# A change to a kernel

A Trainium2 kernel in Tile for eight cores. Each change is traced through the code before it is run; then its result is given, and at the end why.

## The inputs

From the reference program:

~~~python
D_MODEL = 2048
BATCH = 1
SEQ = 256
DEPTH = 2
N_MIXERS = 2
N_HEADS = 16
HEAD_DIM = D_MODEL // N_HEADS
Q_BLOCK = 128
CONV_WIDTH = 3
D_FF = 4 * D_MODEL
N_MOD = 6
RMS_EPS = 1e-6
FORGET_BIAS_CENTER = 3.0
kernel_name = 'fox_shortconv_hybrid_adaln'
_drawn_inputs = setup_float32
def setup_float32(seed: int = 0) -> dict:
    key = jax.random.key(0)
    ks = jax.random.split(key, 16)
    D = D_MODEL
    n_fox = (DEPTH + 1) // 2
    n_conv = DEPTH // 2
    nrm = lambda k, shape, fan_in, mult=1.0: jax.random.normal(k, shape, jnp.float32) * (mult * fan_in ** -0.5)
    return {
        'x': jax.random.normal(ks[0], (BATCH, SEQ, D), jnp.float32),
        'c': jax.random.normal(ks[1], (BATCH, D), jnp.float32),
        'ada_w': nrm(ks[2], (DEPTH, D, N_MOD * D), D, 0.5),
        'ada_b': 0.01 * jax.random.normal(ks[3], (DEPTH, N_MOD * D), jnp.float32),
        'norm_mix': 1.0 + 0.02 * jax.random.normal(ks[4], (DEPTH, D), jnp.float32),
        'norm_mlp': 1.0 + 0.02 * jax.random.normal(ks[5], (DEPTH, D), jnp.float32),
        'fox_w_in': nrm(ks[6], (n_fox, D, 3 * D + N_HEADS), D),
        'fox_b_f': FORGET_BIAS_CENTER + 0.1 * jax.random.normal(ks[7], (n_fox, N_HEADS), jnp.float32),
        'fox_w_out': nrm(ks[8], (n_fox, D, D), D),
        'conv_w_in': nrm(ks[9], (n_conv, D, 3 * D), D),
        'conv_w': nrm(ks[10], (n_conv, CONV_WIDTH, D), CONV_WIDTH),
        'conv_w_out': nrm(ks[11], (n_conv, D, D), D),
        'mlp_w_up': nrm(ks[12], (DEPTH, D, D_FF), D),
        'mlp_w_down': nrm(ks[13], (DEPTH, D_FF, D), D_FF),
        'final_norm': 1.0 + 0.02 * jax.random.normal(ks[14], (D,), jnp.float32),
    }
def setup_float32(seed=0):
    import zlib
    import numpy as np
    out = dict(_drawn_inputs(seed))
    spreads = {}
    factors = {'norm_mix': 4.547, 'norm_mlp': 4.27, 'fox_b_f': 64.0, 'final_norm': 7.657}
    for name, (base, spread) in spreads.items():
        noise = np.random.default_rng([zlib.crc32(name.encode()), seed]).standard_normal(out[name].shape)
        drawn = base * np.exp(spread * noise) if base else spread * noise
        out[name] = __import__('jax').numpy.asarray(drawn.astype(out[name].dtype))
    for name, factor in factors.items():
        out[name] = (out[name] * factor).astype(out[name].dtype)
    return out
def setup_inputs():
    return {k: jnp.asarray(v).astype(jnp.bfloat16) for k, v in setup_float32(0).items()}
~~~

## The kernel

This version passes the check below. Parts that the changes do not touch are left out, as marked.

~~~python
from concourse import mybir
import concourse.bass as bass
from concourse.masks import make_identity
from concourse.libnrt import PhysicalAddress, logical_to_physical_core_id, get_dma_mask_from_physical
# ... lines 5 to 10 stand in the diff
GROUPS = [list(range(8))]
D = 2048
TH = 128
NH = 2
EPS = 1e-6
NEG = -1e30
RING = 16
DEPTH_Q = 4
FU = False
F0B = False
F1B = False
F2B = False
FY = False
def input_shard_spec():
    eight = ("core_a", "core_b", "hbm")
    return {
        "norm_mix": (None, eight),
        "norm_mlp": (None, eight),
        "final_norm": (eight,),
        "conv_w": (None, None, eight),
        "fox_w_out": (None, None, eight),
        "conv_w_out": (None, None, eight),
        "mlp_w_up": (None, None, eight),
        "mlp_w_down": (None, eight, None),
    }
class K:
    pass
def fused_send(tc, cc, sem, src_of, dst_of):
    same = src_of(0) is src_of(1)
    for arm in tc.SwitchCoreId([mybir.EngineType.Pool], n=256):
        me = arm.logical % 8
        base = arm.logical - me
        phys = [logical_to_physical_core_id(base + r, arm.node_id_4, trn_type="TRN2") for r in range(8)]
        mask = min(get_dma_mask_from_physical(arm.pa.phys, p) for p in phys)
        pas = [PhysicalAddress.from_phys(p) for p in phys]
        dst = [bass.Dst(dst_of(me), rid=pas[r].rid, pnc=pas[r].pnc, write_sem=sem.sem) for r in range(8)]
        if same:
            tr = [bass.RemoteDMATransfer(dma_engine_mask=mask, srcs=[src_of(0)], dsts=dst)]
        else:
            tr = [bass.RemoteDMATransfer(dma_engine_mask=mask, srcs=[src_of(r)], dsts=[dst[r]]) for r in range(8)]
        cc.remote_dma_fused(tr)
    return 64
def kernel(tc, ins, outs):
    nc = tc.nc
    out = outs[0]
    nc.scalar.preload_act_table_set("natural_log_exp_and_others")
    from contextlib import ExitStack
    with ExitStack() as es:
        cst = es.enter_context(tc.sbuf_pool(name="cst", bufs=1))
        ring = es.enter_context(tc.sbuf_pool(name="ring", bufs=RING))
        wk = es.enter_context(tc.sbuf_pool(name="wk", bufs=2))
        gp = es.enter_context(tc.sbuf_pool(name="gp", bufs=2))
        pmm = es.enter_context(tc.psum_pool(name="pmm", bufs=4))
        psm = es.enter_context(tc.psum_pool(name="psm", bufs=2))
        pat = es.enter_context(tc.psum_pool(name="pat", bufs=2))
        es.enter_context(tc.manual_schedule(engines={mybir.EngineType.PE, mybir.EngineType.DVE, mybir.EngineType.Activation}))
        def cols(ap2d, off, n):
            return ap2d[:, off:off + n].rearrange("(k p) f -> p k f", p=128)
        def dyn(ap2d, base, n=256):
            return ap2d[:, bass.ds(pid * n + base, n)].rearrange("(k p) f -> p k f", p=128)
        def ada_src(l, c):
            return dyn(ins["ada_w"][l], c * D)
        def up_src(l, j):
            return cols(ins["mlp_w_up"][l], 256 * j, 256)
        def down_src(l, j):
            return ins["mlp_w_down"][l][:, 512 * j:512 * j + 512].rearrange("(k p) f -> p k f", p=128)
        fw = ins["fox_w_in"][0]
        cw = ins["conv_w_in"][0]
        def make_plan(pid):
            A = lambda l, c: (("ada", l, c), ada_src(l, c))
            U = lambda l, j: (("up", l, j), up_src(l, j))
            Dn = lambda l, j: (("down", l, j), down_src(l, j))
            C = lambda i: (("conv", i), dyn(cw, i * D))
            F = lambda i: (("fox", i), dyn(fw, i * D))
            plan = [A(0, 0), A(0, 1), F(0), F(1), F(2), A(0, 2), A(0, 3), (("fox_out",), cols(ins["fox_w_out"][0], 0, 256)), A(0, 4)]
            plan += [U(0, j) for j in range(4)] + [A(0, 5)] + [Dn(0, j) for j in range(4)]
            plan += [A(1, 0), A(1, 1), C(1), C(2), C(0), (("conv_out",), cols(ins["conv_w_out"][0], 0, 256)), A(1, 2), A(1, 3), A(1, 4)]
            plan += [U(1, j) for j in range(4)] + [A(1, 5)] + [Dn(1, j) for j in range(4)]
            return plan
        PRE = ["xt", "xn", "xnT", "hT"]
# ... lines 91 to 101 left out
        def load_next():
            key, src = plan[state.next]
            kt, n = src.shape[1], src.shape[2]
            t = ring.tile([128, kt, n], BF, name="w", tag="w")
# ... lines 106 to 108 left out
            W[key] = t
# ... lines 110 to 114 left out
        def finish(key):
            used.add(key)
            order = PRE + [k for k, _ in plan]
            while state.done < len(order) and order[state.done] in used:
                state.done += 1
            pump()
        vec = cst.tile([48, 128], BF, name="vec")
        nc.vector.memset(vec[:], 0.0)
        ident_f = cst.tile([128, 128], F32, name="ident_f")
        make_identity(nc, ident_f[:])
        ident = cst.tile([128, 128], BF, name="ident")
        nc.vector.tensor_copy(ident[:], ident_f[:])
        ident_h = cst.tile([128, 128], HF, name="ident_h")
        nc.vector.tensor_copy(ident_h[:], ident_f[:])
        gpid = nc.gpsimd.partition_id()
        cvec = cst.tile([16, 128], BF, name="cvec")
        xt = ring.tile([128, NH, D], BF, name="xt", tag="w")
        xn_t = ring.tile([128, NH, D], HF, name="xn", tag="w")
        xnT = ring.tile([128, 16, 256], HF, name="xnT", tag="w")
        hT = ring.tile([128, 16, 256], HF, name="hT", tag="w")
# ... lines 135 to 146 left out
        for l in range(2):
            nc.gpsimd.dma_start(
                out=vec[12 * l:12 + 12 * l, :],
                in_=ins["ada_b"][l].rearrange("(c f) -> c f", f=D)[:, bass.ds(gpid * 256, 256)].rearrange("c (b p) -> c b p", p=128))
        NMIX, NMLP, NFIN, CONVW = 24, 28, 32, 34
        bft = cst.tile([128, 2], BF, name="bft")
        nc.gpsimd.dma_start(out=bft[:], in_=ins["fox_b_f"][:, bass.ds(gpid * 2, 2)].to_broadcast([128, 2]))
        load_next()
        load_next()
        wf = cst.tile([128, 16, 2], BF, name="wf")
        with nc.allow_non_contiguous_dma(reason="two forget columns"):
            nc.sync.dma_start(out=wf[:], in_=dyn(fw, 3 * D, 2))
        load_next()
        xown = cst.tile([128, NH, 256], BF, name="xown")
        nc.sync.dma_start(out=xown[:], in_=xin[:, bass.ds(pid * 256, 256)].rearrange("(h t) f -> t h f", t=128))
        pump()
        ones_f = cst.tile([128, 128], F32, name="ones_f")
        nc.vector.memset(ones_f[:], 1.0)
        ones_b = cst.tile([128, 1], BF, name="ones_b")
        nc.vector.memset(ones_b[:], 1.0)
        eps_t = cst.tile([128, 1], F32, name="eps_t")
        nc.vector.memset(eps_t[:], EPS)
        u0 = cst.tile([128, 256], BF, name="u0")
# ... lines 170 to 172 left out
        u1 = cst.tile([128, 256], BF, name="u1")
# ... lines 174 to 176 left out
        mask_f = cst.tile([128, 128], F32, name="mask_f")
# ... lines 178 to 180 left out
        mask = cst.tile([128, 128], BF, name="mask")
        nc.gpsimd.tensor_copy(mask[:], mask_f[:])
        cu = cst.tile([128, 2, 256 + 2], F32, name="cu")
        nc.gpsimd.memset(cu[:, :, 0:2], 0.0)
        cact = cst.tile([128, 16, 2], BF, name="cact")
        def activate_c():
            pc = psm.tile([128, 16], BF, name="pc", tag="ps")
            nc.tensor.transpose(pc[:], cvec[:], ident[0:16, 0:16])
            cT = cst.tile([128, 16], F32, name="cT")
            nc.vector.tensor_copy(cT[:], pc[:])
            csg = cst.tile([128, 16], F32, name="csg")
            nc.scalar.activation(csg[:], cT[:], ACT.Exp, scale=-1.0)
            nc.vector.tensor_scalar(csg[:], csg[:], 1.0, None, op0=ALU.add)
            nc.vector.reciprocal(csg[:], csg[:])
            nc.vector.tensor_mul(csg[:], csg[:], cT[:])
            nc.vector.tensor_copy(cact[:, :, 0], csg[:])
            nc.vector.tensor_sub(cact[:, :, 1], csg[:], cact[:, :, 0])
        vT = cst.tile([128, 48], F32, name="vT")
        def vectors():
            pv = psm.tile([128, 48], BF, name="pv", tag="ps")
            nc.tensor.transpose(pv[:], vec[:], ident[0:48, 0:48])
            nc.vector.tensor_copy(vT[:], pv[:])
        mods = {}
        def ada(l, c):
            w = W[("ada", l, c)]
            ps = psm.tile([128, 2, 2], F32, name="pada", tag="ps")
            for b in range(2):
                for k in range(16):
                    nc.tensor.matmul(ps[:, b, :], w[:, k, b * 128:(b + 1) * 128], cact[:, k, :],
                                     start=(k == 0), stop=(k == 15))
            m = cst.tile([128, 2], F32, name="mod%d%d" % (l, c))
            nc.vector.tensor_add(m[:], ps[:, :, 0], vT[:, 12 * l + 2 * c:12 * l + 2 * c + 2])
            nc.vector.tensor_add(m[:], ps[:, :, 1], m[:])
            mods[l, c] = m
            finish(("ada", l, c))
        def gain_scale(l, c, row, name):
            a = cst.tile([128, 2], F32, name=name)
            nc.vector.scalar_tensor_tensor(a[:], mods[l, c][:], 1.0, vT[:, row:row + 2], op0=ALU.add, op1=ALU.mult)
            return a
        def exchange(dst, src, pattern, kind, h, fused=False):
            with tc.collective(replica_groups=GROUPS, shared_outs=[dst], sems=1, stream="h%d" % h) as cc:
                (r,) = cc.sems
                if fused and kind == "repeat":
                    if kind == "repeat":
                        inc = fused_send(tc, cc, r, lambda q: src, lambda me: dst[:, me])
                    else:
                        inc = fused_send(tc, cc, r, lambda q: src[:, q, :], lambda me: dst[:, me, :])
                else:
                    inc = cc.remote_dma_broadcast_einops(dst, src, remote_sem=r, **{kind: pattern})
                cc.wait_inc(r, inc, acquire=[dst])
        xinv = {}
        def xstats(h, part=None):
            if part == 1:
                nc.vector.tensor_scalar(xn_t[:, h, :], xt[:, h, :], xinv[h][:], None, op0=ALU.mult)
                return
            ssq = wk.tile([128, 1], F32, name="ssq")
            junk = gp.tile([128, D], BF, name="junk", tag="dsend")
            nc.scalar.activation(junk[:], xt[:, h, :], ACT.Square, accum_out=ssq[:])
            lnv = wk.tile([128, 1], F32, name="lnv")
            nc.scalar.activation(lnv[:], ssq[:], ACT.Ln, bias=eps_t[:], scale=1.0 / D)
            inv = wk.tile([128, 1], F32, name="inv")
            nc.scalar.activation(inv[:], lnv[:], ACT.Exp, scale=-0.5)
            xinv[h] = inv
            if part is None:
                xstats(h, 1)
        def xtrans(h):
            for g in range(2):
                pt = pmm.tile([128, 8, 128], HF, name="pt", tag="mm")
                for k in range(8):
                    nc.tensor.transpose(pt[:, k, :], xn_t[:, h, (8 * g + k) * 128:(8 * g + k + 1) * 128], ident_h[:])
                eng = nc.vector.tensor_copy if g == 0 else nc.scalar.copy
                eng(xnT[:, 8 * g:8 * g + 8, h * TH:(h + 1) * TH], pt[:])
        def hmod(h):
            ts = slice(h * TH, (h + 1) * TH)
            for k in range(16):
                r, b = divmod(k, 2)
                sc, sh0 = ag0[:, r, b:b + 1], ag0[:, r, 2 + b:3 + b]
                if k % 4 == 3:
                    nc.gpsimd.tensor_scalar(hT[:, k, ts], xnT[:, k, ts], sc, sh0, op0=ALU.mult, op1=ALU.add)
                elif k % 2 == 0:
                    nc.vector.tensor_scalar(hT[:, k, ts], xnT[:, k, ts], sc, sh0, op0=ALU.mult, op1=ALU.add)
                else:
                    nc.scalar.activation(hT[:, k, ts], xnT[:, k, ts], ACT.Identity, scale=sc, bias=sh0)
        xres = [None, None]
        def residual():
            pr = pmm.tile([128, 2, 256], BF, name="pr", tag="mm")
            for h in range(NH):
                for b in range(2):
                    nc.tensor.transpose(pr[:, b, h * TH:(h + 1) * TH], xown[:, h, b * 128:(b + 1) * 128], ident[:])
# ... lines 270 to 286 stand in the diff
                nc.vector.tensor_copy(kT[:, :, ts], ps[:])
            if h == 1:
                finish(("fox", i))
        def proj_v(h):
            ts = slice(h * TH, (h + 1) * TH)
            w = W[("fox", 2)]
            ps = pmm.tile([128, 256], F32, name="pvv", tag="mm")
            for k in range(16):
                nc.tensor.matmul(ps[:], hT[:, k, ts], w[:, k, :], start=(k == 0), stop=(k == 15))
            nc.scalar.copy(vv[:, h, :], ps[:])
            if h == 1:
                finish("hT")
                finish(("fox", 2))
        def forget(h):
            ts = slice(h * TH, (h + 1) * TH)
            ps = psm.tile([128, 2], F32, name="pfg", tag="ps")
            for k in range(16):
                nc.tensor.matmul(ps[:], hT[:, k, ts], wf[:, k, :], start=(k == 0), stop=(k == 15))
            z = wk.tile([128, 2], F32, name="z")
            nc.vector.tensor_add(z[:], ps[:], bft[:])
            az = wk.tile([128, 2], F32, name="az")
            nc.scalar.activation(az[:], z[:], ACT.Abs)
            nc.scalar.activation(az[:], az[:], ACT.Exp, scale=-1.0)
            nc.scalar.activation(az[:], az[:], ACT.Ln, bias=1.0)
            lf = wk.tile([128, 2], F32, name="lf")
            nc.vector.scalar_tensor_tensor(lf[:], z[:], 0.0, az[:], op0=ALU.min, op1=ALU.subtract)
            lw = lf[:].rearrange("p (b o) -> p b o", o=1).to_broadcast([128, 2, 128])
            nc.vector.tensor_copy(lfb[:, h, 0], lw)
            nc.vector.tensor_sub(lfb[:, h, 1], lw, lfb[:, h, 0])
        pn_ = {}
        def scores(h):
            nk = (h + 1) * TH
            ts = slice(h * TH, (h + 1) * TH)
            ps = pat.tile([128, 2, 256], F32, name="psc", tag="pa")
            for hd in range(2):
                s = ps[:, hd, 0:nk]
                for e in range(2):
                    nc.tensor.matmul(s, lfb[:, 0, e, hd, :], u0[:, 0:nk], start=(e == 0), stop=False)
                    if h == 1:
                        nc.tensor.matmul(s, lfb[:, 1, e, hd, :], u1[:, 0:nk], start=False, stop=False)
                nc.tensor.matmul(ps[:, hd, ts], ident[:], mask[:], start=False, stop=False)
                nc.tensor.matmul(s, qT[:, hd, ts], kT[:, hd, 0:nk], start=False, stop=True)
            mx = wk.tile([128, 2], F32, name="mx")
            nc.vector.reduce_max(mx[:], ps[:, :, 0:nk], axis=AX.X)
            nc.vector.tensor_scalar(mx[:], mx[:], -1.0, None, op0=ALU.mult)
            pexp = wk.tile([128, 2, 256], HF, name="pexp")
            sm = wk.tile([128, 2], F32, name="sm")
            for hd in range(2):
                nc.scalar.activation(pexp[:, hd, 0:nk], ps[:, hd, 0:nk], ACT.Exp, bias=mx[:, hd:hd + 1],
                                     accum_out=sm[:, hd:hd + 1])
            nc.vector.reciprocal(sm[:], sm[:])
            pn = wk.tile([128, 2, 256], HF, name="pn")
            for hd in range(2):
                nc.vector.tensor_scalar(pn[:, hd, 0:nk], pexp[:, hd, 0:nk], sm[:, hd:hd + 1], None, op0=ALU.mult)
            pn_[h] = pn
        pTs_ = {}
        def ptrans(h):
            pn = pn_[h]
            pT = pat.tile([128, 2, 2, 128], HF, name="pTp", tag="pa")
            pTs = wk.tile([128, 2, 2, 128], HF, name="pTs")
            for hd in range(2):
                for kb in range(h + 1):
                    nc.tensor.transpose(pT[:, hd, kb, :], pn[:, hd, kb * TH:(kb + 1) * TH], ident_h[:])
            nc.vector.tensor_copy(pTs[:, :, 0:h + 1, :], pT[:, :, 0:h + 1, :])
            pTs_[h] = pTs
        def pv_send(h, fused):
            pTs = pTs_[h]
            po = pat.tile([128, 2, TH], F32, name="po", tag="pa")
            for hd in range(2):
                for kb in range(h + 1):
                    nc.tensor.matmul(po[:, hd, :], vv[:, kb, hd * 128:(hd + 1) * 128], pTs[:, hd, kb, :],
                                     start=(kb == 0), stop=(kb == h))
            o = gp.tile([128, 2, TH], HF, name="osend", tag="osend")
            nc.vector.tensor_copy(o[:], po[:])
# ... lines 361 to 394 stand in the diff
            nc.vector.tensor_scalar(dg[:], ident_f[:], inv[:], None, op0=ALU.mult)
            return dg
        def inv_bcast(dg):
            ps = psm.tile([128, 128], F32, name="pib", tag="ps")
            nc.tensor.matmul(ps[:], ones_f[:], dg[:], start=True, stop=True)
            ib = wk.tile([128, 128], F32, name="ib")
            nc.scalar.copy(ib[:], ps[:])
            return ib
        def mixer_out(key, src, gate, h, l):
            w = W[key]
            ps = pmm.tile([128, 2, TH], F32, name="pwo", tag="mm")
            xn = cst.tile([128, 2, TH], F32, name="xmid%d_%d" % (l, h), tag="xmid%d" % h)
            for b in range(2):
                for k in range(16):
                    nc.tensor.matmul(ps[:, b, :], w[:, k, b * 128:(b + 1) * 128], src[:, k // 2, k % 2, :], start=(k == 0), stop=(k == 15))
            for b in range(2):
                nc.vector.scalar_tensor_tensor(xn[:, b, :], ps[:, b, :], gate[:, b:b + 1], xres[h][:, b, :],
                                               op0=ALU.mult, op1=ALU.add)
# ... lines 413 to 452 stand in the diff
            return rg
        def reduce(l, h, rg, gate):
            ps = pmm.tile([128, 2, TH], F32, name="prd", tag="mm")
            for r in range(8):
                nc.tensor.matmul(ps[:].rearrange("p b t -> p (b t)"), ident[:], rg[:, r, :], start=(r == 0), stop=(r == 7))
            xn = cst.tile([128, 2, TH], F32, name="xend%d_%d" % (l, h), tag="xend%d" % h)
            for b in range(2):
# ... lines 460 to 476 stand in the diff
            exchange(yg[:], y[:], "R p b t -> S p R b t", "repeat", h, fused)
            return yg
        grow = cst.tile([128, 256], F32, name="grow")
        frow = cst.tile([128, 256], F32, name="frow")
        def row_of(dst, v):
            ps = pmm.tile([128, 2, 128], F32, name="prow", tag="mm")
            for b in range(2):
                dg = wk.tile([128, 128], F32, name="dgr", tag="dg")
# ... lines 485 to 531 stand in the diff
        vectors()
        ada(0, 0)
        ada(0, 1)
        a0 = gain_scale(0, 1, NMIX, "a0")
        am = cst.tile([128, 4], F32, name="am")
        nc.vector.tensor_copy(am[:, 0:2], a0[:])
        nc.vector.tensor_copy(am[:, 2:4], mods[0, 0][:])
        ag0 = cst.tile([128, 8, 4], F32, name="ag0")
        exchange(ag0[:], am[:], "R p f -> S p R f", "repeat", 0)
        xstats(1, 0)
# ... lines 542 to 554 stand in the diff
        proj_qk(1, 1)
        residual()
        scores(1)
        proj_v(0)
        ptrans(0)
        ada(0, 2)
        og0 = pv_send(0, FU)
        proj_v(1)
        ptrans(1)
# ... lines 564 to 577 stand in the diff
                self.us = [wk.tile([128, 8, TH], BF, name="u", tag="u") for _ in range(2)]
                self.ds = [gp.tile([128, 16, TH], BF, name="dsend", tag="dsend") for _ in range(2)]
                self.ib = [None, None]
            def up(self, h, j, g, last):
                if j == 0:
                    dg = diag_inv(g)
                ps = proj_mm(("up", self.l, j), g, last)
                if j == 0:
                    self.ib[h] = inv_bcast(dg)
                up_evac(ps, self.ib[h], self.us[h], j)
            def down(self, h, j, last):
                down(self.l, h, j, self.us[h], self.ds[h], last)
            def send(self, h):
                return dsend(self.ds[h], h, False)
        M = MLP(0)
        for j in range(4):
            M.up(0, j, g0, False)
            M.up(1, j, g1, True)
        ada(0, 5)
        for j in range(4):
            M.down(0, j, False)
        rg0 = M.send(0)
# ... lines 600 to 670 stand in the diff
~~~

## The check

Each version is built for the chip and then run in the instruction-level simulator with its race detector on. The run must end, and the outputs must be finite and agree with the reference within bounds. A version can fail by a data race, a semaphore race, a deadlock, NaN or inf, wrong values, a read of memory that it has not written, or a refusal by the build. The simulator fills memory that was never written with NaN and refuses most reads of bytes that still belong to an earlier tile. Tile gives a tile its slot at its first write; tiles of one tag take their slots in the order in which the code first writes them, while other ready work may be reordered; a deadlock over slots is found when the kernel is built. The race detector takes semaphore waits and drains, with what follows from them, as order. Queue order serves between TensorE's matmuls and transposes, except in the row-tile case below; on another engine it does not order a compute instruction's write after an earlier compute instruction's read, whatever the distance. It also counts as data races, when nothing orders them, two engines on one PSUM bank and 32-partition quadrant, reads included; two matmuls from different row tiles of one tiling mode into one bank and quadrant; and two Pool instructions in which different Q7 cores both read or both write the same 16 partitions, the cores being counted from each operand's start partition. A wait on an engine's compute instruction covers its earlier compute instructions. Most reads of SBUF or PSUM bytes last written under another tensor's name are refused, padding included.

## Change 1, to the kernel above

~~~diff
--- before.py
+++ after.py
@@ -5,6 +5,7 @@
 BF = mybir.dt.bfloat16
 HF = mybir.dt.float16
 F32 = mybir.dt.float32
+U16 = mybir.dt.uint16
 ALU = mybir.AluOpType
 ACT = mybir.ActivationFunctionType
 AX = mybir.AxisListType
@@ -270,17 +271,19 @@
             for h in range(NH):
                 xres[h] = cst.tile([128, 2, TH], F32, name="xres0_%d" % h)
                 nc.vector.tensor_copy(xres[h][:], pr[:, :, h * TH:(h + 1) * TH])
-        qT = cst.tile([128, 2, 256], HF, name="qT")
-        kT = cst.tile([128, 2, 256], HF, name="kT")
-        vv = cst.tile([128, NH, 256], HF, name="vv")
+        qT = cst.tile([128, 2, 256], HF, name="qT", tag="qT")
+        kT = cst.tile([128, 2, 256], HF, name="kT", tag="kT")
+        vv = cst.tile([128, NH, 256], HF, name="vv", tag="vv")
         lfb = cst.tile([128, NH, 2, 2, 128], BF, name="lfb")
-        def proj_qk(i, h):
+        def proj_qk(i, h, between=None):
             ts = slice(h * TH, (h + 1) * TH)
             w = W[("fox", i)]
             ps = pmm.tile([128, 2, TH], F32, name="pqk", tag="mm")
             for b in range(2):
                 for k in range(16):
                     nc.tensor.matmul(ps[:, b, :], w[:, k, b * 128:(b + 1) * 128], hT[:, k, ts], start=(k == 0), stop=(k == 15))
+                if b == 0 and between is not None:
+                    between()
             if i == 0:
                 nc.scalar.mul(qT[:, :, ts], ps[:], float(128 ** -0.5))
             else:
@@ -361,34 +364,37 @@
             og = gp.tile([128, 8, 2, TH], HF, name="og%d" % h, tag="ex", bufs=4)
             exchange(og[:], o[:], "R p b t -> S p R b t", "repeat", h, fused)
             return og
-        def sumsq(xn):
-            sq = wk.tile([128, 2, TH], BF, name="sq")
-            nc.scalar.activation(sq[:], xn[:], ACT.Square)
+        sq_, ss_ = {}, {}
+        def square(h):
+            sq = wk.tile([128, 2, TH], BF, name="sq", tag="sq")
+            nc.scalar.activation(sq[:], xres[h][:], ACT.Square)
+            sq_[h] = sq
+        def sumsq(h):
             ps = psm.tile([128, 1], F32, name="pss", tag="ps")
             for b in range(2):
-                nc.tensor.matmul(ps[:], sq[:, b, :], ones_b[:], start=(b == 0), stop=(b == 1))
-            m = gp.tile([128, 2, TH + 2], BF, name="msg")
-            nc.vector.tensor_copy(m[:, 0, TH + 1:TH + 2], ps[:])
-            nc.vector.tensor_sub(m[:, 1, TH + 1:TH + 2], ps[:], m[:, 0, TH + 1:TH + 2])
-            return m
-        def msend(m, xn, h, a, sh, fused):
-            for b in range(2):
-                nc.vector.tensor_scalar(m[:, b, 0:TH], xn[:, b, :], a[:, b:b + 1], None, op0=ALU.mult)
-            if sh is None:
-                nc.vector.memset(m[:, :, TH:TH + 1], 0.0)
-            else:
-                nc.vector.tensor_copy(m[:, :, TH:TH + 1], sh[:].rearrange("p (b o) -> p b o", o=1))
-            g = gp.tile([128, 16, TH + 2], BF, name="g%d" % h, tag="g")
-            exchange(g[:].rearrange("p (r b) t -> p r b t", b=2), m[:], "R p b t -> S p R b t", "repeat", h, fused)
+                nc.tensor.matmul(ps[:], sq_[h][:, b, :], ones_b[:], start=(b == 0), stop=(b == 1))
+            ss_[h] = ps
+        def msend(h, a, sh, fused=False):
+            m = gp.tile([128, 2, TH + 4], BF, name="msg", tag="msg")
+            for b in range(2):
+                nc.vector.tensor_scalar(m[:, b, 0:TH], xres[h][:, b, :], a[:, b:b + 1], None, op0=ALU.mult)
+            nc.vector.tensor_copy(m[:, :, TH:TH + 2], sh[:].rearrange("p (b o) -> p b o", o=1).to_broadcast([128, 2, 2]))
+            nc.vector.tensor_copy(m[:, :, TH + 2:TH + 4].bitcast(F32), ss_[h][:].rearrange("p (b o) -> p b o", o=1).to_broadcast([128, 2, 1]))
+            g = gp.tile([128, 16, TH + 4], BF, name="g%d" % h, tag="g")
+            exchange(g[:].bitcast(U16).rearrange("p (r b) t -> p r b t", b=2), m[:].bitcast(U16), "R p b t -> S p R b t", "repeat", h, fused)
             return g
+        def inv_of(ssum):
+            lnv = wk.tile([128, 1], F32, name="lnv2")
+            n = ssum.shape[0]
+            nc.scalar.activation(lnv[0:n], ssum, ACT.Ln, bias=eps_t[0:n], scale=1.0 / D)
+            inv = wk.tile([128, 1], F32, name="inv2")
+            nc.scalar.activation(inv[0:n], lnv[0:n], ACT.Exp, scale=-0.5)
+            return inv
         def token_inv(g):
             ss = wk.tile([128, 1], F32, name="ss")
-            nc.vector.reduce_sum(ss[:], g[:, :, TH + 1:TH + 2].rearrange("p k o -> p (k o)"), axis=AX.X)
-            lnv = wk.tile([128, 1], F32, name="lnv2")
-            nc.scalar.activation(lnv[:], ss[:], ACT.Ln, bias=eps_t[:], scale=1.0 / D)
-            inv = wk.tile([128, 1], F32, name="inv2")
-            nc.scalar.activation(inv[:], lnv[:], ACT.Exp, scale=-0.5)
-            return inv
+            part = g[:].rearrange("p (r b) t -> p r b t", b=2)[:, :, 0, TH + 2:TH + 4].bitcast(F32)
+            nc.vector.reduce_sum(ss[:], part, axis=AX.XY)
+            return inv_of(ss[:])
         def diag_inv(g):
             inv = token_inv(g)
             dg = wk.tile([128, 128], F32, name="dg")
@@ -413,40 +419,39 @@
             xres[h] = xn
             if h == 1:
                 finish(key)
-        def proj_mm(key, g, last):
+        def proj_mm(key, g, last, between=None):
             w = W[key]
             ps = pmm.tile([128, 2, TH + 1], F32, name="pup", tag="mm")
             for b in range(2):
                 for k in range(16):
                     nc.tensor.matmul(ps[:, b, :], w[:, k, b * 128:(b + 1) * 128], g[:, k, 0:TH + 1],
                                      start=(k == 0), stop=(k == 15))
+                if b == 0 and between is not None:
+                    between()
             if last:
                 finish(key)
             return ps
+        def times_inv(ps, ib, name):
+            t = wk.tile([128, 2, TH], F32, name=name)
+            nc.vector.tensor_mul(t[:], ps[:, :, 0:TH], ib[:].rearrange("p (o t) -> p o t", o=1).to_broadcast([128, 2, TH]))
+            return t
         def up_evac(ps, ib, u, j):
-            for b in range(2):
-                t = wk.tile([128, TH], F32, name="t1")
-                nc.vector.tensor_mul(t[:], ps[:, b, 0:TH], ib[:])
-                t2 = wk.tile([128, TH], F32, name="t2")
-                nc.vector.tensor_scalar(t2[:], t[:], ps[:, b, TH:TH + 1], 0.0, op0=ALU.add, op1=ALU.max)
-                nc.scalar.activation(u[:, 2 * j + b, :], t2[:], ACT.Square)
-        def conv_evac(ps, ib, i):
-            z = wk.tile([128, 2, TH], F32, name="cz%d" % i)
-            for b in range(2):
-                nc.vector.tensor_mul(z[:, b, :], ps[:, b, 0:TH], ib[:])
-                nc.vector.tensor_scalar(z[:, b, :], z[:, b, :], ps[:, b, TH:TH + 1], None, op0=ALU.add)
-            return z
-        def down(l, h, j, u, s, last):
+            t = times_inv(ps, ib, "t1")
+            t2 = wk.tile([128, 2, TH], F32, name="t2")
+            for b in range(2):
+                nc.vector.tensor_scalar(t2[:, b, :], t[:, b, :], ps[:, b, TH:TH + 1], 0.0, op0=ALU.add, op1=ALU.max)
+            nc.scalar.activation(u[:, 2 * j:2 * j + 2, :], t2[:], ACT.Square)
+        def down(l, h, j, u, s, last, t0=0, tn=TH):
             w = W[("down", l, j)]
-            ps = pmm.tile([128, 4, TH], F32, name="pdn", tag="mm")
-            for b in range(4):
-                for k in range(8):
-                    nc.tensor.matmul(ps[:, b, :], w[:, k, b * 128:(b + 1) * 128], u[:, k, :],
-                                     start=(k == 0), stop=(k == 7))
+            for q in range(2):
+                ps = pmm.tile([128, 2, TH], F32, name="pdn", tag="mm")
+                for b in range(2):
+                    for k in range(8):
+                        nc.tensor.matmul(ps[:, b, 0:tn], w[:, k, (2 * q + b) * 128:(2 * q + b + 1) * 128], u[:, k, t0:t0 + tn],
+                                         start=(k == 0), stop=(k == 7))
+                (nc.scalar.copy, nc.vector.tensor_copy)[q](s[:, 4 * j + 2 * q:4 * j + 2 * q + 2, 0:tn], ps[:, :, 0:tn])
             if last:
                 finish(("down", l, j))
-            nc.scalar.copy(s[:, 4 * j:4 * j + 2, :], ps[:, 0:2, :])
-            nc.vector.tensor_copy(s[:, 4 * j + 2:4 * j + 4, :], ps[:, 2:4, :])
         def dsend(s, h, fused):
             rg = gp.tile([128, 8, 256], BF, name="rg%d" % h, tag="ex", bufs=4)
             exchange(rg[:], s[:].rearrange("p (r b) t -> p r (b t)", b=2), "R p S f -> S p R f", "rearrange", h, fused)
@@ -460,17 +465,34 @@
                 nc.vector.scalar_tensor_tensor(xn[:, b, :], ps[:, b, :], gate[:, b:b + 1], xres[h][:, b, :],
                                                op0=ALU.mult, op1=ALU.add)
             xres[h] = xn
-        def conv_gate(h, pz):
+        cst_ = {}
+        def conv_c(h, ps, ib):
+            t = times_inv(ps, ib, "t1")
+            z = wk.tile([128, 2, TH], F32, name="czc")
+            for b in range(2):
+                nc.vector.tensor_scalar(z[:, b, :], t[:, b, :], ps[:, b, TH:TH + 1], None, op0=ALU.add)
+            cst_["z"] = z
+        def conv_u(h, ps, ib):
+            t = times_inv(ps, ib, "t1")
+            z = cst_["z"]
+            o0 = h * TH
+            acc = wk.tile([128, 2, TH], F32, name="acc")
+            for b in range(2):
+                nc.vector.scalar_tensor_tensor(cu[:, b, 2 + o0:2 + o0 + TH], t[:, b, :], ps[:, b, TH:TH + 1], z[:, b, :],
+                                               op0=ALU.add, op1=ALU.mult)
+            for b in range(2):
+                nc.vector.tensor_scalar(acc[:, b, :], cu[:, b, o0:o0 + TH], vT[:, CONVW + b:CONVW + 1 + b], None, op0=ALU.mult)
+                for t_ in (1, 2):
+                    nc.vector.scalar_tensor_tensor(acc[:, b, :], cu[:, b, o0 + t_:o0 + t_ + TH],
+                                                   vT[:, CONVW + 2 * t_ + b:CONVW + 2 * t_ + b + 1],
+                                                   acc[:, b, :], op0=ALU.mult, op1=ALU.add)
+            cst_["acc"] = acc
+        def conv_b(h, ps, ib):
+            t = times_inv(ps, ib, "t1")
             y = gp.tile([128, 2, TH], BF, name="ysend", tag="osend")
-            nc.gpsimd.tensor_mul(cu[:, :, 2 + h * TH:2 + (h + 1) * TH], pz[1][:], pz[2][:])
-            for b in range(2):
-                acc = wk.tile([128, TH], F32, name="acc")
-                o0 = h * TH
-                nc.vector.tensor_scalar(acc[:], cu[:, b, o0:o0 + TH], vT[:, CONVW + b:CONVW + 1 + b], None, op0=ALU.mult)
-                for t in (1, 2):
-                    nc.vector.scalar_tensor_tensor(acc[:], cu[:, b, o0 + t:o0 + t + TH], vT[:, CONVW + 2 * t + b:CONVW + 2 * t + b + 1],
-                                                   acc[:], op0=ALU.mult, op1=ALU.add)
-                nc.vector.tensor_mul(y[:, b, :], acc[:], pz[0][:, b, :])
+            for b in range(2):
+                nc.vector.scalar_tensor_tensor(y[:, b, :], t[:, b, :], ps[:, b, TH:TH + 1], cst_["acc"][:, b, :],
+                                               op0=ALU.add, op1=ALU.mult)
             return y
         def ysend(h, y, fused):
             yg = gp.tile([128, 8, 2, TH], BF, name="yg%d" % h, tag="ex", bufs=4)
@@ -485,47 +507,43 @@
                 nc.vector.tensor_scalar(dg[:], ident_f[:], v[:, b:b + 1], None, op0=ALU.mult)
                 nc.tensor.matmul(ps[:, b, :], ones_f[:], dg[:], start=True, stop=True)
             nc.vector.tensor_copy(dst[:], ps[:].rearrange("p b t -> p (b t)"))
-        def xmid_rows(h):
+        def xmid_rows(h, t0, tn, tag):
             ps = pmm.tile([128, 2, 128], F32, name="pxm", tag="mm")
             for b in range(2):
-                nc.tensor.transpose(ps[:, b, :], xres[h][:, b, :], ident_f[:])
-            t = wk.tile([128, 256], F32, name="xrow", tag="cz1")
-            nc.vector.tensor_copy(t[:], ps[:].rearrange("p b t -> p (b t)"))
+                nc.tensor.transpose(ps[0:tn, b, :], xres[h][:, b, t0:t0 + tn], ident_f[:])
+            t = cst.tile([128, 256], F32, name="xrow_%s" % tag, tag=tag)
+            nc.vector.tensor_copy(t[0:tn], ps[0:tn].rearrange("p b t -> p (b t)"))
             return t
-        def last_reduce(h, rg, xrow):
+        def tail_send(s, tn, h):
+            rg = gp.tile([128, 8, 2, tn], BF, name="rgt%d" % h, tag="ex", bufs=4)
+            exchange(rg[:].rearrange("p r b t -> p r (b t)"), s.rearrange("p (r b) t -> p r (b t)", b=2),
+                     "R p S f -> S p R f", "rearrange", h)
+            return rg
+        def last_reduce(h, rg, xrow, tn):
             ps = pmm.tile([128, 256], F32, name="plr", tag="mm")
             for b in range(2):
                 for r in range(8):
-                    nc.tensor.matmul(ps[:, b * 128:(b + 1) * 128], rg[:, r, b * 128:(b + 1) * 128], ident[:],
+                    nc.tensor.matmul(ps[0:tn, b * 128:(b + 1) * 128], rg[:, r, b, :], ident[:],
                                      start=(r == 0), stop=(r == 7))
-            xf = wk.tile([128, 256], F32, name="xf", tag="cz0")
-            nc.vector.tensor_mul(xf[:], ps[:], grow[:])
-            nc.vector.tensor_add(xf[:], xf[:], xrow[:])
+            xf = wk.tile([128, 256], F32, name="xf")
+            nc.vector.tensor_mul(xf[0:tn], ps[0:tn], grow[0:tn])
+            nc.vector.tensor_add(xf[0:tn], xf[0:tn], xrow[0:tn])
             m = gp.tile([128, 258], BF, name="fmsg", tag="msg")
             sq = wk.tile([128, 256], BF, name="fsq", tag="sq")
-            ssq = wk.tile([128, 1], F32, name="fss")
-            nc.scalar.activation(sq[:], xf[:], ACT.Square, accum_out=ssq[:])
-            nc.vector.tensor_mul(m[:, 0:256], xf[:], frow[:])
-            nc.vector.tensor_copy(m[:, 256:257], ssq[:])
-            nc.vector.tensor_sub(m[:, 257:258], ssq[:], m[:, 256:257])
-            g = gp.tile([128, 8, 258], BF, name="fg%d" % h, tag="g")
-            exchange(g[:], m[:], "R p f -> S p R f", "repeat", h)
+            nc.scalar.activation(sq[0:tn], xf[0:tn], ACT.Square, accum_out=m[0:tn, 256:258].bitcast(F32))
+            nc.vector.tensor_mul(m[0:tn, 0:256], xf[0:tn], frow[0:tn])
+            g = gp.tile([128, 8, 258], BF, name="fg", tag="g")
+            exchange(g[0:tn].bitcast(U16), m[0:tn].bitcast(U16), "R p f -> S p R f", "repeat", h)
             return g
-        def final(h, g):
+        def final(row0, tn, g, queues):
             ss = wk.tile([128, 1], F32, name="ss")
-            nc.vector.reduce_sum(ss[:], g[:, :, 256:258], axis=AX.XY)
-            lnv = wk.tile([128, 1], F32, name="lnv2")
-            nc.scalar.activation(lnv[:], ss[:], ACT.Ln, bias=eps_t[:], scale=1.0 / D)
-            inv = wk.tile([128, 1], F32, name="inv2")
-            nc.scalar.activation(inv[:], lnv[:], ACT.Exp, scale=-0.5)
+            nc.vector.reduce_sum(ss[0:tn], g[0:tn, :, 256:258].bitcast(F32), axis=AX.XY)
+            inv = inv_of(ss[0:tn])
             ot = ring.tile([128, 8, 256], BF, name="ot", tag="w")
             for q in range(2):
-                if q == 0:
-                    nc.vector.tensor_scalar(ot[:, 0:4, :], g[:, 0:4, 0:256], inv[:], None, op0=ALU.mult)
-                else:
-                    nc.scalar.activation(ot[:, 4:8, :], g[:, 4:8, 0:256], ACT.Copy, scale=inv[:])
-                (nc.sync, nc.scalar)[q].dma_start(out=out[0, h * TH:(h + 1) * TH, 1024 * q:1024 * q + 1024],
-                                                 in_=ot[:, 4 * q:4 * q + 4, :].rearrange("p r f -> p (r f)"))
+                nc.vector.tensor_scalar(ot[0:tn, 4 * q:4 * q + 4, :], g[0:tn, 4 * q:4 * q + 4, 0:256], inv[0:tn], None, op0=ALU.mult)
+                queues[q].dma_start(out=out[0, row0:row0 + tn, 1024 * q:1024 * q + 1024],
+                                    in_=ot[0:tn, 4 * q:4 * q + 4, :].rearrange("p r f -> p (r f)"))
         activate_c()
         xstats(0)
         xtrans(0)
@@ -542,13 +560,14 @@
         hmod(0)
         xstats(1, 1)
         finish("xt")
-        proj_qk(0, 0)
-        xtrans(1)
-        finish("xn")
+        def second_half():
+            xtrans(1)
+            finish("xn")
+            hmod(1)
+            finish("xnT")
+        proj_qk(0, 0, second_half)
+        proj_qk(1, 0)
         forget(0)
-        hmod(1)
-        finish("xnT")
-        proj_qk(1, 0)
         proj_qk(0, 1)
         scores(0)
         forget(1)
@@ -564,14 +583,16 @@
         ada(0, 3)
         og1 = pv_send(1, FU)
         mixer_out(("fox_out",), og0, mods[0, 2], 0, 0)
+        square(0)
         ada(0, 4)
-        m0 = sumsq(xres[0])
         a = gain_scale(0, 4, NMLP, "amlp0")
         sh = mods[0, 3]
-        g0 = msend(m0, xres[0], 0, a, sh, False)
+        sumsq(0)
+        g0 = msend(0, a, sh)
         mixer_out(("fox_out",), og1, mods[0, 2], 1, 0)
-        m1 = sumsq(xres[1])
-        g1 = msend(m1, xres[1], 1, a, sh, F0B)
+        square(1)
+        sumsq(1)
+        g1 = msend(1, a, sh)
         class MLP:
             def __init__(self, l):
                 self.l = l
@@ -600,71 +621,76 @@
         M.down(1, 0, True)
         M.down(1, 1, True)
         reduce(0, 0, rg0, mods[0, 5])
+        square(0)
         ada(1, 0)
+        sumsq(0)
         ada(1, 1)
         a = gain_scale(1, 1, NMIX + 2, "amix1")
         sh = mods[1, 0]
+        g0 = msend(0, a, sh)
         M.down(1, 2, True)
-        m0 = sumsq(xres[0])
-        g0 = msend(m0, xres[0], 0, a, sh, False)
         M.down(1, 3, True)
         rg1 = M.send(1)
         dg0 = diag_inv(g0)
-        pz0, pz1 = {}, {}
         ps = proj_mm(("conv", 1), g0, False)
         ib0 = inv_bcast(dg0)
-        pz0[1] = conv_evac(ps, ib0, 1)
+        conv_c(0, ps, ib0)
+        ps = proj_mm(("conv", 2), g0, False)
+        conv_u(0, ps, ib0)
         reduce(0, 1, rg1, mods[0, 5])
-        ps = proj_mm(("conv", 2), g0, False)
-        pz0[2] = conv_evac(ps, ib0, 2)
-        m1 = sumsq(xres[1])
-        g1 = msend(m1, xres[1], 1, a, sh, F1B)
-        ps = proj_mm(("conv", 0), g0, False)
-        pz0[0] = conv_evac(ps, ib0, 0)
-        y0 = conv_gate(0, pz0)
-        yg0 = ysend(0, y0, FY)
+        square(1)
+        ps = proj_mm(("conv", 0), g0, False, lambda: sumsq(1))
+        g1 = msend(1, a, sh)
+        yg0 = ysend(0, conv_b(0, ps, ib0), False)
+        row_of(frow, vT[:, NFIN:NFIN + 2])
+        ada(1, 2)
         dg1 = diag_inv(g1)
         ps = proj_mm(("conv", 1), g1, True)
         ib1 = inv_bcast(dg1)
-        pz1[1] = conv_evac(ps, ib1, 1)
+        conv_c(1, ps, ib1)
         ps = proj_mm(("conv", 2), g1, True)
-        pz1[2] = conv_evac(ps, ib1, 2)
-        ps = proj_mm(("conv", 0), g1, True)
-        pz1[0] = conv_evac(ps, ib1, 0)
-        y1 = conv_gate(1, pz1)
-        yg1 = ysend(1, y1, FY)
-        ada(1, 2)
+        conv_u(1, ps, ib1)
         mixer_out(("conv_out",), yg0, mods[1, 2], 0, 1)
+        square(0)
         ada(1, 3)
-        row_of(frow, vT[:, NFIN:NFIN + 2])
-        m0 = sumsq(xres[0])
+        sumsq(0)
         ada(1, 4)
         a = gain_scale(1, 4, NMLP + 2, "amlp1")
         sh = mods[1, 3]
-        g0 = msend(m0, xres[0], 0, a, sh, False)
-        mixer_out(("conv_out",), yg1, mods[1, 2], 1, 1)
-        xr0 = xmid_rows(0)
-        m1 = sumsq(xres[1])
-        g1 = msend(m1, xres[1], 1, a, sh, F2B)
+        g0 = msend(0, a, sh)
+        ps = proj_mm(("conv", 0), g1, True)
+        yg1 = ysend(1, conv_b(1, ps, ib1), False)
+        xr0 = xmid_rows(0, 0, TH, "qT")
         M = MLP(1)
         M.up(0, 0, g0, False)
         M.up(0, 1, g0, False)
+        mixer_out(("conv_out",), yg1, mods[1, 2], 1, 1)
+        square(1)
         M.up(0, 2, g0, False)
+        sumsq(1)
+        g1 = msend(1, a, sh)
         M.up(0, 3, g0, False)
+        xr1 = xmid_rows(1, 0, 64, "kT")
+        xr2 = xmid_rows(1, 64, 64, "vv")
         for j in range(4):
             M.up(1, j, g1, True)
         ada(1, 5)
-        row_of(grow, mods[1, 5])
-        xr1 = xmid_rows(1)
         for j in range(4):
             M.down(0, j, False)
-        rg0 = M.send(0)
-        M.down(1, 0, True)
-        M.down(1, 1, True)
-        g0 = last_reduce(0, rg0, xr0)
-        M.down(1, 2, True)
-        M.down(1, 3, True)
-        rg1 = M.send(1)
-        final(0, g0)
-        g1 = last_reduce(1, rg1, xr1)
-        final(1, g1)
+        rg0 = tail_send(M.ds[0][:], TH, 0)
+        row_of(grow, mods[1, 5])
+        both = M.ds[1][:].rearrange("p k t -> p (k t)").rearrange("p (i k t) -> p i k t", i=2, k=16)
+        sb = [both[:, i] for i in range(2)]
+        for j in range(4):
+            down(1, 1, j, M.us[1], sb[0], False, 0, 64)
+        rg1 = tail_send(sb[0], 64, 1)
+        g0 = last_reduce(0, rg0, xr0, TH)
+        for j in range(3):
+            down(1, 1, j, M.us[1], sb[1], True, 64, 64)
+        g1 = last_reduce(1, rg1, xr1, 64)
+        down(1, 1, 3, M.us[1], sb[1], True, 64, 64)
+        rg2 = tail_send(sb[1], 64, 0)
+        final(0, TH, g0, (nc.sync, nc.sync))
+        g2 = last_reduce(0, rg2, xr2, 64)
+        final(TH, 64, g1, (nc.sync, nc.sync))
+        final(TH + 64, 64, g2, (nc.sync, nc.scalar))
~~~

### Trace

**Step 1. Hunks.**
- `U16` is added. `qT`, `kT` and `vv` get tags in `cst`. `proj_qk` gains a callback after b == 0.
- `sumsq` is split into `square` (ACT, tag "sq") and `sumsq` (PE into psm "ps", kept in `ss_`). `msend` builds a 132-column `msg` with an fp32 sum in columns 130:132, and `g` becomes [128,16,132].
- `inv_of` is added, and `token_inv` reads through an fp32 bitcast.
- `proj_mm` gains a callback. `times_inv`, `up_evac` and `down` (two 2-block PSUM tiles and a token range) are rewritten.
- `conv_gate`, whose multiply into `cu` ran on Pool, becomes `conv_c`, `conv_u` and `conv_b` on DVE.
- `xmid_rows`, `tail_send`, `last_reduce` and `final` take row counts. `xrow` lives in the tags "qT", "kT" and "vv".
- The schedule is reordered, and the tail splits half 1 into 64 + 64 tokens.

**Step 2. `proj_qk(0, 0, second_half)`.** Can PE stall on a pmm slot held by its own open tile? pmm has 4 slots. `pt` for h=0 took two, `pqk` takes a third, and `xtrans(1)` takes two more in turn. The second of those reuses a slot whose `pt` was copied out earlier. `xn_t[:,1]` is written by `xstats(1, 1)`, which is traced before. `ag0` is already consumed by `hmod(0)`. On ACT the order is copy, `hmod(1)` parts, then the `qT` scaling, and none waits on a later instruction. The group b=0 is stopped before the callback, so a later `start` in that bank clears bits but no data.

**Step 3. `ss_[h]` held in PSUM.** psm has two slots. Layer 0: `sumsq(0)` is followed directly by `msend`. Before the conv: `sumsq(0)`, `ada(1, 1)`, `msend`. pss holds one slot and pada takes the other, released by DVE adds that precede `msend` on DVE. `ada(1, 4)` has the same shape. In the callback `lambda: sumsq(1)`, nothing else in psm comes before `msend(1)`. At `M.up(0, 2)`, then `sumsq(1)` and `msend`, j=2 makes no `inv_bcast`. No cycle of slots forms.

**Step 4. `msg` bytes.** Columns 0:128 come from `tensor_scalar`, 128:130 from `sh` broadcast to [128,2,2], and 130:132 from the sum as one fp32. The byte offset is 260 and the row step 264, both multiples of 4. `ss_[h][:]` is [128,1], viewed as [128,1,1] and broadcast to [128,2,1]. DVE has one PSUM input here. All 132 columns are written before the exchange. The reader takes `[:, :, 0, TH + 2:TH + 4].bitcast(F32)`, giving [128,8,1] with a step of 528 bytes; it sums eight cores' partials once each, since only b=0 is taken. The matmul reads `0:TH + 1`, so the duplicate shift column is unused. Values agree.

**Step 5. Convolution.** `conv_u(0)` uses `z` from `conv_c(0)`, and `conv_b(0)` uses acc of h=0. `conv_c(1)` overwrites the dictionary entry only afterwards. `acc` of h=1 survives until `conv_b(1)`, with no `acc` tile between. For h=0, `cu[:, b, 0:128]` starts with the two zeroed columns; for h=1 it starts at 128, written by h=0. In `scalar_tensor_tensor`, `t` and `z` are SBUF tensors and `ps[:, b, TH:TH+1]` is a pointer scalar. The Trainium skill's PSUM page allows one PSUM tensor input and does not count pointer scalars. `ib` has two slots: `ib1` is last read by `conv_b(1)`, before `M.up(0, 0)` takes the slot of `ib0`.

**Step 6. Ring and `finish`.** Does the early use of `ada(1, 2)` to `ada(1, 4)` and `up` outrun the loads? conv 1 is plan index 20; A(1,2) is 24, A(1,4) is 26, and up 0 and 1 are 27 and 28. With sixteen slots from the oldest unfinished entry, index 20 leaves room to 35. At the first `M.up`, the oldest is conv_out at 23. Lines 91 to 114 are left out, so the exact `pump` limit is unseen; slot capacity suffices. The `ot` tiles are numbers 40 to 42 in the tag and take slots of weight tiles that are finished.

**Step 7. "g" and "ex".** fg(0) takes the slot of the last g0, whose last read is `M.up(0, 3)`. fg(1) takes that of g1, last read by `M.up(1, 3)`. fg(2) needs fg(0) free: `final(0, TH, g0, ...)` stands before `last_reduce(0, rg2, ...)`. "ex" has four slots: rgt0 and rgt1 follow rg0 and rg1, and the third takes the slot of yg0, read by the earlier `mixer_out`. Stream h0 carries rgt0, fg, rgt2, fg in that order on each core.

**Step 8. Tail with 64 tokens.** `both` splits 2048 contiguous elements into [2,16,64]. `down(..., sb[0], False, 0, 64)` writes blocks 4j to 4j+3: j=0 fills 0..3 and j=3 fills 12..15, so all 16 are filled before `tail_send`. For `sb[1]`, j=0..2 and then 3 precede its send. The two halves share no byte. In `last_reduce`, lhsT is [128,64] and the output is `ps[0:64]`, K=128, so one row tile. `xr1` holds tokens 0..63 and `xr2` 64..127, matched with g1 and g2 and rows 128 and 192. Every later read is `[0:tn]`, so unwritten partitions of `fmsg`, `g` and `xrow` stay unread. `accum_out` lies at byte 512, one aligned fp32.

**Step 9. `xrow` slots.** `qT`, `kT` and `vv` are 1024 bytes each, as is [128,256] F32. Their readers, `scores(1)` and `pv_send(1)`, are in layer 0. xr0, xr1 and xr2 have distinct tags, so no live row is overwritten. `frow` is formed before the second conv half, and `grow` before the first `last_reduce`.

**Step 10. Space, in bytes per partition.** Ring: 16 x 8192 = 131072. gp: dsend 8192, osend 1024, ex 16384, g 8448, msg 1088, giving 35136. wk: eleven small tags 704, pexp/pn/pTs 6144, sq/dg/ib 3072, u 4096, t1/t2/czc/acc/xf 10240, giving 24256. Printed cst tiles with 32-byte padding: 21472. The sum is 211936. The skill's SBUF page gives about 208 KiB usable, about 212,800, so about 900 remain. Growth over the old code is 960 in wk and 128 in gp. Tiles in left-out lines could matter; none is shown.

**Step 11. PSUM conflicts and removed Pool work.** `down` now gives ACT and DVE separate tiles, hence separate banks. `finish` comes after the copies and frees only weights. Removing `nc.gpsimd.tensor_mul` leaves the zeroing of `cu` on Pool, a cross-engine dependency that Tile tracks.

**Step 12. Weighing.** No certain fault appears. The remaining doubts are the narrow SBUF margin and 64-partition exchanges. The riskiest new access is fg(2) arriving in the slot of fg(0), closed by `final(0, TH, g0, (nc.sync, nc.sync))` standing before it. The forecast is a pass.

Verdict before the run: it passes the check (chance of passing: 77 in 100).

### Result

The version passed the check.

## Why change 1 passed

A near version read memory that it had not written, or went out of bounds:

~~~text
concourse.bass_interp.WorkerFailure: Worker process crashed during simulation: 1 (exit code 1), 4 (exit code 1), 6 (exit code 1), 7 (exit code 1), 8 (exit code 1)
Worker 1 raised RuntimeError: Attempt to read data for sbuf tensor msg_947 (id: 100) accessed memory that's partially uninitialized
(The other workers' errors are in this exception's `raised`, and on stderr.)
~~~

From that version to this one:

~~~diff
--- before.py
+++ after.py
@@ -6,4 +6,5 @@
 HF = mybir.dt.float16
 F32 = mybir.dt.float32
+U16 = mybir.dt.uint16
 ALU = mybir.AluOpType
 ACT = mybir.ActivationFunctionType
@@ -378,8 +379,8 @@
             for b in range(2):
                 nc.vector.tensor_scalar(m[:, b, 0:TH], xres[h][:, b, :], a[:, b:b + 1], None, op0=ALU.mult)
-            nc.vector.tensor_copy(m[:, :, TH:TH + 1], sh[:].rearrange("p (b o) -> p b o", o=1))
-            nc.vector.tensor_copy(m[:, 0, TH + 2:TH + 4].bitcast(F32), ss_[h][:])
+            nc.vector.tensor_copy(m[:, :, TH:TH + 2], sh[:].rearrange("p (b o) -> p b o", o=1).to_broadcast([128, 2, 2]))
+            nc.vector.tensor_copy(m[:, :, TH + 2:TH + 4].bitcast(F32), ss_[h][:].rearrange("p (b o) -> p b o", o=1).to_broadcast([128, 2, 1]))
             g = gp.tile([128, 16, TH + 4], BF, name="g%d" % h, tag="g")
-            exchange(g[:].rearrange("p (r b) t -> p r b t", b=2), m[:], "R p b t -> S p R b t", "repeat", h, fused)
+            exchange(g[:].bitcast(U16).rearrange("p (r b) t -> p r b t", b=2), m[:].bitcast(U16), "R p b t -> S p R b t", "repeat", h, fused)
             return g
         def inv_of(ssum):
@@ -528,10 +529,10 @@
             nc.vector.tensor_mul(xf[0:tn], ps[0:tn], grow[0:tn])
             nc.vector.tensor_add(xf[0:tn], xf[0:tn], xrow[0:tn])
-            m = gp.tile([128, 260], BF, name="fmsg", tag="msg")
+            m = gp.tile([128, 258], BF, name="fmsg", tag="msg")
             sq = wk.tile([128, 256], BF, name="fsq", tag="sq")
             nc.scalar.activation(sq[0:tn], xf[0:tn], ACT.Square, accum_out=m[0:tn, 256:258].bitcast(F32))
             nc.vector.tensor_mul(m[0:tn, 0:256], xf[0:tn], frow[0:tn])
-            g = gp.tile([128, 8, 260], BF, name="fg", tag="g")
-            exchange(g[0:tn], m[0:tn], "R p f -> S p R f", "repeat", h)
+            g = gp.tile([128, 8, 258], BF, name="fg", tag="g")
+            exchange(g[0:tn].bitcast(U16), m[0:tn].bitcast(U16), "R p f -> S p R f", "repeat", h)
             return g
         def final(row0, tn, g, queues):
~~~

The easiest place to break was the new message tile: `exchange` sends all of `m[:]`, so each of its 2 x 132 columns per partition must be written under that name first. Three writes cover them: columns 0:128 by the loop over b, 128:130 by `sh[:].rearrange("p (b o) -> p b o", o=1).to_broadcast([128, 2, 2])`, and 130:132 by the fp32 copy with `.to_broadcast([128, 2, 1])`, for both b.

The near version wrote only column 128 (`TH:TH + 1`) and, for b=0 alone, 130:132. Column 129 of both blocks and 130:132 of b=1 stayed unwritten. Its message, a partially uninitialized read of `msg_947`, fits that. The name is that of the `msend` tile, which settles the site; the message does not name the instruction, but the send in `exchange` is the only printed reader of that tile.

The same edit narrows `fmsg` from 260 to 258 columns, all written: 0:256 by `tensor_mul`, 256:258 by `accum_out`. At 260, columns 258:260 would have been sent unwritten (not run on its own). The rule, that a send like this one may not read unwritten bytes, comes from the checker's statement and the message. The `.bitcast(U16)` views alter the type of the transfer, not its coverage; what they prevent is not run.

On a chip. No chip run of this version is shown, and a pass in the simulator leaves that open.

The trace in hindsight. The forecast was right. Step 4 decided it: it counted "All 132 columns are written before the exchange", which is exactly what the near version lacked. Step 8 covers the final message only through "Every later read is `[0:tn]`" and the byte at which `accum_out` lies; it did not state that columns 0:256 and 256:258 fill all 258, though the printed writes do. In step 10, the terms 131072, 35136, 24256 and 21472 add to 211936, leaving about 900 of about 212,800; the cst term counts printed tiles alone, so tiles in left-out lines would add to it, and the build settles that space sufficed. Step 6 rested on the left-out `pump`; the pass settles that no deadlock arose.

To carry over. When a message tile sent whole is widened or padded for alignment, count the columns written in every block under that tile's name against the columns sent, padding included.
